# A change to a kernel

A Trainium2 kernel in raw Bass. Each change is traced through the code before it is run; then its result is given, and at the end why.

## The inputs

From the reference program:

~~~python
D_MODEL = 1024
BATCH = 1
SEQ = 256
DEPTH = 2
HEAD_DIM = 64
MEM_DIM = D_MODEL // 4
MEM_HEADS = MEM_DIM // HEAD_DIM
MEM_LEN = 256
FOX_DIM = D_MODEL - MEM_DIM
FOX_HEADS = FOX_DIM // HEAD_DIM
CONV_DIM = D_MODEL - MEM_DIM
CONV_WIDTH = 31
Q_BLOCK = 128
D_FF = ((8 * D_MODEL // 3 + 127) // 128) * 128
N_EXPERTS = 8
TOP_K = 2
EXPERT_FF = 7 * D_MODEL // 2
EXPERT_BLOCK = 128
N_FOX = (DEPTH + 1) // 2
N_CONV = DEPTH // 2
EPS = 1e-6
NEG_INF = -1e30
DEPTH_2 = 1
CHUNK = 64
N_DIFF_HEADS = 4
N_SB_HEADS = 8
DIFF_WIDTH = N_DIFF_HEADS * 2 * HEAD_DIM
SB_WIDTH = N_SB_HEADS * HEAD_DIM
MIX_WIDTH = DIFF_WIDTH + SB_WIDTH
IN_WIDTH = 3 * MIX_WIDTH
D_FF_2 = 4 * D_MODEL
ROPE_THETA = 10000.0
NORM_EPS = 1e-6
N_MOD = 6
_drawn_inputs = setup_inputs
def setup_inputs(seed=0):
    out = dict(first_inputs(seed))
    for name, value in second_inputs(seed + 1).items():
        if name != "x":
            out[name + "_2"] = value
    return out
def setup_inputs(seed=0):
    import zlib
    import numpy as np
    out = dict(_drawn_inputs(seed))
    spreads = {}
    factors = {'norm_mix': 3.631,
     'norm_mem': 8.0,
     'g_mq': 8.0,
     'g_mk': 8.0,
     'fox_g_q': 8.0,
     'fox_g_k': 7.895,
     'conv_b_in': 3.987,
     'conv_dw_b': 3.052,
     'conv_ln_g': 4.541,
     'conv_ln_b': 5.178,
     'ada_b_2': 3.416,
     'mix_norm_g_2': 8.0,
     'lambda_q1_2': 8.0,
     'lambda_k1_2': 8.0,
     'lambda_k2_2': 8.0,
     'diff_subln_g_2': 158.892,
     'ffn_norm_g_2': 18.603,
     'final_norm_g_2': 23.795}
    for name, (base, spread) in spreads.items():
        noise = np.random.default_rng([zlib.crc32(name.encode()), seed]).standard_normal(out[name].shape)
        drawn = base * np.exp(spread * noise) if base else spread * noise
        out[name] = __import__('jax').numpy.asarray(drawn.astype(out[name].dtype))
    for name, factor in factors.items():
        out[name] = (out[name] * factor).astype(out[name].dtype)
    return out
~~~

## The kernel

This version passes the check below. Parts that the changes do not touch are left out, as marked.

~~~python
from contextlib import ExitStack
import numpy as np
import concourse.bass as bass
from concourse import mybir
F32 = mybir.dt.float32
F32R = mybir.dt.float32r
I32 = mybir.dt.int32
U32 = mybir.dt.uint32
ALU = mybir.AluOpType
ACT = mybir.ActivationFunctionType
AX_X = mybir.AxisListType.X
P = 128
D = 1024
KT = D // P
T = 256
TT = T // P
# ... lines 17 to 21 left out
CONV = 768
CT = CONV // P
TAPS = 31
PAD = TAPS - 1
# ... lines 26 to 30 left out
E = 8
EFF = 3584
EFT = EFF // P
CAP = 128
EXTRA = 3
MAXBLK = E + EXTRA
# ... lines 37 to 44 left out
C_ID, C_HEAD, C_ONES = 0, P, 2 * P
C_EPS = 3 * P
C_ROT = C_EPS + 1
# ... lines 48 to 110 left out
def with_modulation(order):
    out, n = [], 0
    for name in order:
        out.append(name)
        if name[0] == "d" and n < ADA_UNITS:
            per = 3 if int(name[1:]) % 3 == 0 else 2
# ... lines 117 to 126 left out
UNITS = UNITS_A + UNITS_B
NUMBER = {name: n for n, name in enumerate(UNITS)}
SPLIT = [name for name in UNITS if not name.startswith("ada")]
POS = {name: p for p, name in enumerate(SPLIT)}
QK_UNITS = ["mk0", "mq0", "fq0", "fq1", "fq2", "fk0", "fk1", "fk2", "mk1", "mq1"]
U0 = len(UNITS_A)
POS0 = len([name for name in UNITS_A if name in POS])
# ... lines 134 to 140 stand in the diff
        self.fills, self.drains, self.at = [0] * 8, [0] * 8, {}
    def add(self, name, bank, own_signal=False, own_drain=False):
        assert name not in self.at, name
        self.at[name] = (bank, self.fills[bank] + 1, self.drains[bank])
        if not own_drain:
            self.drains[bank] += 1
        if not own_signal:
            self.fills[bank] += 1
def build(nc, x_dram, mem_dram, c_dram, cst_dram, cols_dram, main_dram, moe_dram, out):
    ctx = ExitStack()
    with ctx:
        def sb(name, shape, dt=F32):
            return ctx.enter_context(nc.sbuf_tensor(name, shape, dt))
        sems = {}
        def sem(name):
            if name not in sems:
                sems[name] = ctx.enter_context(nc.semaphore(name))
            return sems[name]
# ... lines 159 to 165 left out
        hT = sb("hT", [P, KT, T])
        big = sb("big", [P, 8192])
# ... lines 168 to 176 left out
        nmx = sb("nmx", [P, 3, TT])
        ssum = sb("ssum", [P, 3, TT])
        rsum = sb("rsum", [P, 3, TT])
        gq8 = sb("gq8", [P, 3])
        mod = sb("mod", [P, 48])
        gs = sb("gs", [P, 2, KT])
        lam = sb("lam", [P, 8])
        mx8 = sb("mx8", [P, TT, 8])
        ix8 = sb("ix8", [P, TT, 8], U32)
        lg = sb("lg", [P, TT, E])
# ... lines 187 to 192 stand in the diff
        pexp = sb("pexp", [P, 32])
        etab = sb("etab", [1, 16], I32)
        nbt = sb("nbt", [1, 2], I32)
        warm_out = sb("warm_out", [P, 12])
        def cc(at, n=P):
            return cst[:, at:at + n]
        ident, headones, ones, rot = cc(C_ID), cc(C_HEAD), cc(C_ONES), cc(C_ROT)
# ... lines 200 to 202 left out
        def view(at, a, b, base=None):
            return (big if base is None else base)[:, at:at + a * b].rearrange("p (a b) -> p a b", a=a)
# ... lines 205 to 207 left out
        mem0 = view(0, KT, T)
        x_sq = big[:, 6144:8192]
        upad = view(0, CT, PAD + T)
        cacc = view(1792, CT, T)
        abuf = view(3328, CT, T)
        mem1 = view(3328, KT, T)
        q1 = view(4864, 2, T)
        mkz1 = view(5376, MEM_HEADS, T)
        mv1 = view(6400, TT, MEM)
        c_row = big[:, 6400:6400 + D]
# ... lines 218 to 223 stand in the diff
        scat_b = big[:, 5632:5632 + T]
        sb_l = view(2048, 4, 3 * P)
        normed = view(0, KT, T, sqz)
        selh = sqz[:, 0:FOX_HEADS * P].rearrange("p (h m) -> p h m", h=FOX_HEADS)
        negc = sqz[:, FOX_HEADS * P:FOX_HEADS * P + T]
        xgh = flat(xh)[:, 0:KT * CAP].rearrange("p (a b) -> p a b", a=KT)
        xgl = flat(xl)[:, 0:KT * CAP].rearrange("p (a b) -> p a b", a=KT)
        sg = att_p
        sb_b = view(0, 4, 3 * P, sqz)
# ... lines 233 to 235 left out
        sb_a = att_flat[:, 768:1536].rearrange("p (a b) -> p a b", a=2)
        def pair_of(t, j):
            return t[:, 2 * j:2 * j + 2, :].rearrange("p a b -> p (a b)")
# ... lines 239 to 244 stand in the diff
        S.add("nsum0", 6)
        product("mk0", 0)
# ... lines 247 to 263 left out
        def add_maps(kinds):
            first = len(maps)
# ... lines 266 to 321 left out
        for j in range(4):
            S.add(f"ztok{j}", j)
        S.add("mcum", 5)
        S.add("krow", 4)
        for j in range(2):
            S.add(f"gather{j}", MOE_BANK[f"G{j}"][0], own_drain=True)
# ... lines 328 to 334 stand in the diff
        for j, name in enumerate(WIN):
            product(name, (1 + j) % 4)
# ... lines 337 to 364 left out
        def bank(name):
            return ps[:, S.at[name][0], :]
# ... lines 367 to 370 left out
        def wait_filled(eng, name):
            b, k, _ = S.at[name]
            eng.wait_ge(sem(f"filled{b}"), k)
        def wait_drained(eng, name):
            b, _, k = S.at[name]
            eng.wait_ge(sem(f"drained{b}"), k + 1)
# ... lines 377 to 382 left out
        def wait_done(eng, name, nb=None):
            eng.wait_ge(sem("unit_done"), past_moe(POS[name] + 1, nb))
        def wait_loaded(eng, n, nb=None):
# ... lines 386 to 404 left out
        def _(sp):
            def load(n, nb=None):
                if n >= RAW:
                    before = UNITS[n - RAW]
                    if before not in POS:
                        sp.wait_ge(sem("ada_done"), int(before[3:]) + 1)
                    elif n >= U0 + RAW or n < U0:
                        sp.wait_ge(sem("lo_ready"), past_moe(POS[before] + 1, nb))
                    else:
                        sp.wait_ge(sem("lo_ready"), past_moe(POS0 + n - U0 - RAW + 1, nb))
                src = main_dram[n:n + 1, :, :].rearrange("a p f -> p (a f)")
                sp.dma_start(raw[:, n % RAW, :], src).then_inc(sem(f"ring_loaded{n % RAW}"), 16)
            def load_expert(j, e):
                s = (U0 + j) % RAW
                src = moe_dram[e, j:j + 1, :, :].rearrange("a b p f -> p (a b f)")
                sp.dma_start(raw[:, s, :], src).then_inc(sem(f"ring_loaded{s}"), 16)
            load(0)
            sp.dma_start(flat(mem0), mem_dram).then_inc(sem("ld_mem"), 16)
            sp.dma_start(cst[:, 0:C_ROT], cst_dram[:, 0:C_ROT]).then_inc(sem("ld_cst"), 16)
            sp.dma_start(cols[:, :], cols_dram).then_inc(sem("ld_cols"), 16)
# ... lines 425 to 435 stand in the diff
            with sp.Fori(0, last) as i:
                e = sp.value_load(etab[0:1, bass.ds(i + 1, 1)], min_val=0, max_val=E - 1)
# ... lines 438 to 443 stand in the diff
                k = KT // 2 * half
                wait_raw(sp, "final", k + KT // 2 - 1)
                sp.dma_start(out[:, T * k:T * (k + KT // 2)],
                             sqz[:, T * k:T * (k + KT // 2)]).then_inc(sem("stored"), 16)
            sp.wait_ge(sem("stored"), 32)
        @block.gpsimd
        def _(pool):
            def zero_keys(keys, name):
                pool.memset(keys[:, :, :], 0.0).then_inc(sem(name), 1)
            def subtract_hi(name, src=normed):
                for k in range(POOL_TILES[name]):
                    wait_hi(pool, name, k)
                    pool.tensor_tensor(xl[:, k, :], src[:, k, :], xh[:, k, :].bitcast(F32),
                                       ALU.subtract).then_inc(sem("norm_lo_pool"), 1)
# ... lines 458 to 463 left out
            def normalise(rng):
                for a in rng:
                    w0, w1 = (P, 3 * P) if maps[a]["kind"] != "mem" else (T, 2 * T)
# ... lines 467 to 471 left out
            normalise(fox_maps)
            pool.wait_ge(sem("att_pv"), len(fox_maps))
# ... lines 474 to 480 stand in the diff
                pool.tensor_tensor(al[:, c % 2, :], sg[:, c % 2, :], ah[:, c % 2, :].bitcast(F32),
                                   ALU.subtract).then_inc(sem("hid_lo"), 1)
# ... lines 483 to 485 left out
                if name == f"u{FF0_CH - 1}":
                    subtract_hi("mem1")
# ... lines 488 to 495 stand in the diff
            normalise(diff_maps)
            sbm = cc(C_SBM)
# ... lines 498 to 511 left out
        def _(act):
            step = [0]
            def link(ins):
                step[0] += 1
                ins.then_inc(sem("act_step"), 1)
                act.wait_ge(sem("act_step"), step[0])
# ... lines 518 to 534 left out
            def square(src, dst, j):
                act.activation(dst[:, 512 * j:512 * j + 512], pair_of(src, j), ACT.Square).then_inc(sem("norm_sq"), 1)
# ... lines 537 to 747 left out
            for j in range(4):
                wait_filled(act, f"ztok{j}")
                act.activation(z_tok[:, j // 2, 512 * (j % 2):512 * (j % 2) + 512], bank(f"ztok{j}"),
                               ACT.Copy).then_inc(drained(f"ztok{j}"), 1)
            act.wait_ge(sem("gate_diff"), 1)
            act.activation(pexp[:, 0:2], pexp[:, 0:2], ACT.Exp).then_inc(sem("gate_exp"), 1)
            for j in range(2):
                wait_filled(act, f"gather{j}")
                act.activation(four_of(xgh, j), bank(f"gather{j}"), ACT.Copy).then_inc(sem("gather_hi"), 1)
            act.wait_ge(sem("moe_plan"), 2)
            nb = act.value_load(nbt[0:1, 0:1], min_val=E, max_val=MAXBLK)
            with act.Fori(0, nb) as i:
# ... lines 760 to 764 left out
                def turned_hi(c):
                    b, per, use = MOE_BANK[f"T{c}"]
                    act.wait_ge(sem(f"moe_filled{b}"), i * per + use + 1)
                    act.activation(ah[:, c % 2, :], ps[:, b, :], ACT.Copy).then_inc(sem("moe_hid_hi"), 1)
                for j, (kind, c, half) in enumerate(MOE_ORDER):
                    if kind == "g" and half == 1:
                        act.wait_ge(sem("unit_done"), i * MOE_UNITS + POS0 + j + 1)
                        act.activation(sg[:, c % 2, :], ps[:, 2 * (c % 2), :], ACT.Silu).then_inc(sem("moe_silu"), 1)
                    split_next(j)
                    if kind == "g" and half == 1 and c >= 1:
                        turned_hi(c - 1)
                    if (kind, c, half) == ("d", MOE_CH - 2, 1):
                        turned_hi(MOE_CH - 1)
                        for g in range(2):
# ... lines 779 to 784 stand in the diff
            warm(ACT.Sqrt)
            for j in range(4):
                wait_drained(act, f"scat{j}")
                square(hT, sqz, j)
# ... lines 789 to 799 left out
            for j in range(2):
                wait_done(act, f"sq{j}", nb)
                act.activation(pair_of(qT, 2 + j), bank(f"sq{j}"), ACT.Copy, scale=SCALE).then_inc(drained(f"sq{j}"), 1)
# ... lines 803 to 820 left out
            for j in range(2):
                for g in range(2):
                    wait_drained(act, f"pv{diff_maps[0] // 2 + 2 * j + g}")
                act.activation(att_pT[:, j, :], pair_of(qT, j), ACT.Square).then_inc(sem("sub_sq"), 1)
# ... lines 825 to 867 left out
        def _(pe):
            mm = nc.tensor.matmul
# ... lines 870 to 891 left out
            def head_sum(k):
                pe.wait_ge(sem("qk_sq"), k + 1)
                claim(pe, f"qsum{k}")
                mm(bank(f"qsum{k}"), headones, att_pT[:, k % 2, :], start=True, stop=True).then_inc(filled(f"qsum{k}"), 1)
# ... lines 896 to 925 left out
            def down(name, acc, c, last, count, nb=None):
# ... lines 927 to 930 left out
                pe.wait_ge(sem("hid_lo"), count)
# ... lines 932 to 944 left out
            mm(bank("lam")[:, 0:2], ones, lam[:, 0:2], start=True, stop=True).then_inc(filled("lam"), 1)
# ... lines 946 to 970 left out
            def attention(rng, meanwhile=None):
                n, a0 = len(rng), rng[0]
                for i in range(n + PV_LAG):
# ... lines 974 to 991 left out
                    if 0 <= i - PV_LAG < n:
# ... lines 993 to 1000 left out
                        last = m["kind"] != "diff" or a % 2 == 1
                        mm(o[:, 0:T], m["v"][0], pT[:, 0:T], start=not second, stop=False, skip_group_check=True)
                        if m["kind"] == "mem":
                            ins = mm(o[:, 0:T], m["v"][1], pT[:, T:2 * T], start=False, stop=last,
                                     skip_group_check=True)
                        else:
                            ins = mm(o[:, P:T], m["v"][1], pT[:, T:T + P], start=False, stop=last,
                                     skip_group_check=True)
# ... lines 1009 to 1052 left out
            for c in range(CT):
                if c < CT_PE:
                    wait_drained(pe, f"conv{c}")
                else:
                    pe.wait_ge(sem("conv_tap"), DVE_TAPS - CT + c + 1)
# ... lines 1058 to 1066 left out
            for j in range(4):
                by_channels(f"co{j}", ready=(lambda k: pe.wait_ge(sem("conv_lo"), min(k + 1, CT))) if j == 0 else None)
# ... lines 1069 to 1079 left out
            mm(b[:, 0:E], tri, M[0], start=True, stop=True)
            mm(b[:, E:2 * E], ones, M[0], start=True, stop=False)
            mm(b[:, E:2 * E], tri, M[1], start=False, stop=True)
            mm(b[:, 2 * E:3 * E], ones, M[0], start=True, stop=False)
            mm(b[:, 2 * E:3 * E], ones, M[1], start=False, stop=True).then_inc(filled("mcum"), 1)
            by_token(3)
            def as_rows(name, src):
                claim(pe, name)
                for a in range(2):
                    for t in range(TT):
# ... lines 1090 to 1097 stand in the diff
                        ins = mm(psum[:, CAP * c:CAP * c + CAP], z_tok[:, t, P * (4 * j + c):P * (4 * j + c) + P],
                                 sel[:, t, :], start=(t == 0), stop=(t == TT - 1))
                return ins
            for j in range(4):
                wait_drained(pe, f"ztok{j}")
            pe.wait_ge(sem("moe_sel"), TT)
# ... lines 1104 to 1117 stand in the diff
            with pe.Fori(0, nb) as i:
                def unit(j, k):
                    p = POS0 + j
                    pe.wait_ge(sem("lo_ready"), i * MOE_UNITS + p + 1)
                    return [w[:, p % SPL, :].rearrange("p (k n) -> p k n", k=k) for w in (wh, wl)]
                def spare(use):
                    b, per, at = MOE_BANK[use]
                    pe.wait_ge(sem(f"moe_drained{b}"), i * per + at + 1)
                    return ps[:, b, :], sem(f"moe_filled{b}")
                def spare_drained(use):
                    b, per, at = MOE_BANK[use]
                    pe.wait_ge(sem(f"moe_drained{b}"), i * per + at + 2)
                def turned(c):
                    pe.wait_ge(sem("moe_prod"), i * MOE_CH + c + 1)
                    psum, done = spare(f"T{c}")
# ... lines 1133 to 1141 stand in the diff
                        pe.wait_ge(sem(f"moe_drained{b}"), i * len(MOE_USES[b]) + 1)
                    if kind in "gu":
                        b = 2 * (c % 2) + (kind == "u")
                        w = unit(j, 4)
                        for k in range(4):
                            x = [t[:, 4 * half + k, :] for t in (xgh, xgl)]
                            ins = exact(ps[:, b, :], x, (w[0][:, k, :], w[1][:, k, :]), half == 0 and k == 0,
                                        half == 1 and k == 3)
                    else:
                        w = unit(j, 2)
                        if half == 0:
                            spare_drained(f"T{c}")
                            if c == 0:
                                pe.wait_ge(sem("moe_y"), i * 2 + 1)
                                for b in (4, 5):
                                    pe.wait_ge(sem(f"drained{b}"), before_moe[b])
                        for k in range(2):
                            s = slice(P * (2 * half + k), P * (2 * half + k) + P)
                            for o in range(2):
                                n = slice(512 * o, 512 * o + 512)
                                ins = exact(ps[:, 4 + o, :], (ah[:, c % 2, s], al[:, c % 2, s]),
                                            (w[0][:, k, n], w[1][:, k, n]), c == 0 and half == 0 and k == 0,
                                            c == MOE_CH - 1 and half == 1 and k == 1)
# ... lines 1165 to 1187 stand in the diff
                if name[1] == "v":
                    by_tokens(name, nb)
                else:
                    by_channels(name, nb, arriving("mix2") if j == 0 else None)
                if 1 <= j <= 4:
                    wait_drained(pe, ROPED[j - 1])
                    claim(pe, f"rot{j - 1}")
                    mm(bank(f"rot{j - 1}"), rot, att_pT[:, (j - 1) % 2, :], start=True,
# ... lines 1196 to 1200 left out
            def sb_scores(i):
# ... lines 1202 to 1204 left out
                mm(s[:, T:T + P], k[:, P:T], q[:, P:T], start=True, stop=True).then_inc(filled(f"sbs{i}"), 1)
            for i in (*pair(0), *pair(1)):
                sb_scores(i)
            for j in range(2):
                pe.wait_ge(sem("sub_sq"), j + 1)
                claim(pe, f"sub{j}")
                mm(bank(f"sub{j}"), ones, att_pT[:, j, :], start=True, stop=True).then_inc(filled(f"sub{j}"), 1)
            for g in range(SB_PAIRS + 1):
                for i in pair(g):
# ... lines 1214 to 1218 left out
                    mm(x[:, T:T + P], sufx, m[:, T:T + P], start=True, stop=True,
                       skip_group_check=True).then_inc(filled(f"sbx{i}"), 1)
                for i in pair(g + 2):
                    sb_scores(i)
                for i in pair(g - 1):
# ... lines 1224 to 1229 left out
                    mm(o[:, P:T], v[1], sb_a[:, i % 2, T:T + P], start=False, stop=True,
                       skip_group_check=True).then_inc(sem("sb_pv"), 1)
# ... lines 1232 to 1245 left out
        def _(dve):
            V = nc.vector
            step = [0]
            def link(ins):
                step[0] += 1
                ins.then_inc(sem("dve_step"), 1)
                dve.wait_ge(sem("dve_step"), step[0])
            def stt(out_, in0, scalar, in1, op0, op1):
                return V.scalar_tensor_tensor(out=out_, in0=in0, scalar=scalar, in1=in1, op0=op0, op1=op1)
# ... lines 1255 to 1285 left out
            def norm_shifted(name, gain, scale, at):
                for k in range(KT + 2):
# ... lines 1288 to 1290 left out
                    if k >= 2:
                        t = k - 2
                        wait_hi(dve, name, t)
                        stt(xl[:, t, :], normed[:, t, :], mod[:, at + t:at + t + 1], xh[:, t, :].bitcast(F32), ALU.add,
                            ALU.subtract).then_inc(sem("norm_lo_dve"), 1)
# ... lines 1296 to 1336 left out
            stt(lsf[:, 0, :, :], lsf[:, 0, :, :], 0.0, lsf[:, 1, :, :], ALU.min,
                ALU.subtract).then_inc(sem("fox_logf"), 1)
            split_after("mq0")
            for j in range(6):
                split_after(UNITS_A[3 + j])
                if j == 0:
                    qk_scale("mq0", [(qT[:, 6:8, :], 0, P, gq8[:, 1:2])])
                    wait_lo(dve, "x")
                    V.tensor_copy(selh, ident[:, 0:FOX_HEADS].unsqueeze(2).broadcast_to([P, FOX_HEADS, P])).then_inc(
# ... lines 1346 to 1406 left out
            def residual(name, j):
                h2 = pair_of(hT, j)
                V.tensor_tensor(h2, h2, bank(name), ALU.add).then_inc(drained(name), 1)
# ... lines 1410 to 1419 left out
            def modulation(j):
# ... lines 1421 to 1425 left out
                for o in range(2):
                    ins = V.scalar_tensor_tensor(out=w[:, o, :], in0=w[:, o, :], scalar=1.0, in1=c_row, op0=ALU.mult,
# ... lines 1428 to 1451 left out
            stt(gs[:, 0, :], mod[:, 8:16], 1.0, gains(V_MIX2), ALU.add, ALU.mult)
            stt(gs[:, 1, :], mod[:, 32:40], 1.0, gains(V_FFN2), ALU.add, ALU.mult).then_inc(sem("gs_ready"), 1)
            wait_drained(dve, "lam")
            link(V.tensor_tensor(lam[:, 5:6], lam[:, 3:4], lam[:, 2:3], ALU.subtract))
            link(V.tensor_scalar(lam[:, 6:7], lam[:, 5:6], LAMBDA_INIT, None, ALU.subtract))
            link(V.tensor_scalar(lam[:, 7:8], col(V_SUB), 1.0 - LAMBDA_INIT, None, ALU.mult))
            split_after("mk1")
            norm_lo("mix1")
            split_after("mv1")
            dve.wait_ge(sem("keys1_zeroed"), 1)
# ... lines 1462 to 1467 stand in the diff
                    V.tensor_tensor(upad[:, 2 * j - 6:2 * j - 4, PAD:PAD + T], abuf[:, 2 * j - 6:2 * j - 4, :],
                                    cacc[:, 2 * j - 6:2 * j - 4, :], ALU.mult).then_inc(sem("glu"), 1)
# ... lines 1470 to 1473 left out
            def convolve(first, last):
                for n in range(first, last):
                    tap, c = n // (CT - CT_PE), CT_PE + n % (CT - CT_PE)
# ... lines 1477 to 1480 left out
                    else:
                        dve.wait_ge(sem("conv_tap"), n - (CT - CT_PE) + 1)
# ... lines 1483 to 1493 left out
            for c in range(CT):
                V.tensor_tensor(cacc[:, c, :], cacc[:, c, :], rn[:, :], ALU.subtract).then_inc(sem("ln_centred"), 1)
# ... lines 1496 to 1524 left out
            marks = plan_f[:, 0, :]
            V.tensor_tensor(marks, oh[:, 0, :, :].rearrange("p a b -> p (a b)"),
                            oh[:, 1, :, :].rearrange("p a b -> p (a b)"), ALU.add).then_inc(sem("moe_marks"), 1)
            V.tensor_tensor(pexp[:, 0:2].unsqueeze(2), mx8[:, :, 1:2], mx8[:, :, 0:1],
                            ALU.subtract).then_inc(sem("gate_diff"), 1)
# ... lines 1530 to 1533 left out
            V.tensor_copy(plan_f[:, 2, 0:E], bank("mcum")[:, 2 * E:3 * E]).then_inc(drained("mcum"), 1)
# ... lines 1535 to 1547 left out
            link(V.tensor_tensor(two(9), two(8), plan_f[:, 7, 0:E].unsqueeze(1).broadcast_to([P, TT, E]), ALU.mult))
            link(V.tensor_tensor(plan_f[:, 10, :], plan_f[:, 9, :], pos, ALU.add))
            link(V.tensor_scalar(plan_f[:, 11, 0:E], ei, float(CAP), None, ALU.mult))
            link(V.tensor_tensor(two(12), two(10), plan_f[:, 11, 0:E].unsqueeze(1).broadcast_to([P, TT, E]), ALU.add))
            for a in range(2):
                r = plan_f[:, 13 + a, :].rearrange("p (a b) -> p a b", a=TT)
                link(V.tensor_tensor(r, oh[:, a, :, :], two(12), ALU.mult))
                ins = V.tensor_reduce(kcol[:, a, :], r, AX_X, ALU.add)
                if a == 0:
# ... lines 1557 to 1579 stand in the diff
            link(V.tensor_scalar(pexp[0:1, 16:16 + EXTRA], pexp[0:1, 16:16 + EXTRA], float(E - 1), None, ALU.min))
            V.tensor_copy(etab[0:1, 0:E], cst[0:1, C_EI:C_EI + E])
            V.tensor_copy(etab[0:1, E:E + EXTRA], pexp[0:1, 16:16 + EXTRA]).then_inc(sem("moe_plan"), 1)
            V.tensor_copy(nbt[0:1, 0:1], pexp[0:1, 8:9])
            V.tensor_scalar(nbt[0:1, 1:2], pexp[0:1, 8:9], -1.0, None, ALU.add).then_inc(sem("moe_plan"), 1)
            dve.wait_ge(sem("gate_exp"), 1)
            link(V.tensor_scalar(pexp[:, 2:4], pexp[:, 0:2], 1.0, None, ALU.add))
# ... lines 1587 to 1592 stand in the diff
                dve.wait_ge(sem("gather_hi"), j + 1)
                rest(four_of(xgl, j), bank(f"gather{j}"),
                     four_of(xgh, j)).then_inc(sem(f"moe_drained{MOE_BANK[f'G{j}'][0]}"), 1)
            wait_filled(dve, "grow")
            V.tensor_copy(krow[:, 2:4, :].rearrange("p a b -> p (a b)"), bank("grow")).then_inc(drained("grow"), 1)
# ... lines 1598 to 1604 stand in the diff
                def split_next(j):
                    n, p = U0 + j + SPL, POS0 + j + SPL
                    dve.wait_ge(sem("hi_ready"), i * MOE_UNITS + p + 1)
                    rest(wl[:, p % SPL, :], raw[:, n % RAW, :], wh[:, p % SPL, :]).then_inc(sem("lo_ready"), 1)
                def turned_lo(c):
# ... lines 1610 to 1620 stand in the diff
                        dve.wait_ge(sem("moe_silu"), i * MOE_CH + c + 1)
                        V.tensor_tensor(sg[:, c % 2, :], sg[:, c % 2, :], ps[:, 2 * (c % 2) + 1, :],
                                        ALU.mult).then_inc(sem("moe_prod"), 1)
# ... lines 1624 to 1642 stand in the diff
                            b = MOE_BANK[f"G{g}"][0]
                            dve.wait_ge(sem("gather_hi"), i * 2 + 2 + g + 1)
                            rest(four_of(xgl, g), ps[:, b, :], four_of(xgh, g)).then_inc(sem(f"moe_drained{b}"), 1)
            for j in range(4):
                wait_filled(dve, f"scat{j}")
                residual(f"scat{j}", j)
# ... lines 1649 to 1697 left out
            for g in range(SB_PAIRS):
# ... lines 1699 to 1704 left out
                for i in pair(g):
                    if i >= 4:
                        dve.wait_ge(sem("sb_exp"), i - 3)
                    stt(sb_b[:, i % 4, :], bank(f"sbs{i}")[:, 0:3 * P], 0.0, sb_l[:, i % 4, :], ALU.min,
                        ALU.subtract).then_inc(drained(f"sbs{i}"), 1)
# ... lines 1710 to 1712 left out
                stt(qT[:, g, :], qT[:, g, :], lam[:, 7:8], r, ALU.mult, ALU.mult).then_inc(sem("sub_out"), 1)
                for i in pair(g):
                    wait_filled(dve, f"sbx{i}")
                    wait_drained(dve, f"sbs{i}")
                    V.tensor_tensor(sb_b[:, i % 4, :], sb_b[:, i % 4, :], bank(f"sbx{i}")[:, 0:3 * P],
                                    ALU.subtract).then_inc(drained(f"sbx{i}"), 1)
# ... lines 1719 to 1764 left out
def main_units(A):
    fox, kv, win = A["fox_w_in"][0], A["w_mem_kv"], A["w_in_2"][0]
    by_name = {}
    def put(prefixes, units):
        per = len(units) // len(prefixes)
# ... lines 1770 to 1792 left out
    for j, (kind, c, half) in enumerate(MOE_ORDER):
# ... lines 1794 to 1806 left out
    for at, name in ((V_MIX, "norm_mix"), (V_MEM, "norm_mem"), (V_FFN, "norm_ffn"), (V_CB, "conv_b_in"),
                     (V_DWB, "conv_dw_b"), (V_LNG, "conv_ln_g"), (V_LNB, "conv_ln_b"), (V_MIX2, "mix_norm_g_2"),
                     (V_FFN2, "ffn_norm_g_2"), (V_FIN2, "final_norm_g_2"), (V_SUB, "diff_subln_g_2"),
                     (V_ADA, "ada_b_2"), (V_TAP, "conv_dw")):
        put(at, A[name])
    for at, name in ((V_FGQ, "fox_g_q"), (V_FGK, "fox_g_k"), (V_GMQ, "g_mq"), (V_GMK, "g_mk")):
# ... lines 1813 to 1832 left out
        drams.append(nc.dram_tensor(name, a.shape, F32, kind="ExternalInput").ap())
# ... lines 1834 to 1838 left out
~~~

## The check

Each version is built for the chip and then run in the instruction-level simulator with its race detector on. The run must end, and the outputs must be finite and agree with the reference within bounds. A version can fail by a data race, a semaphore race, a deadlock, NaN or inf, wrong values, a read of memory that it has not written, or a refusal by the build. The simulator fills memory that was never written with NaN and refuses most reads of bytes that still belong to an earlier tile.

## Change 1, to the kernel above

~~~diff
--- before.py
+++ after.py
@@ -134,7 +134,7 @@
 MOE_ORDER = [(name[0], int(name[1:]), half) for name in ffn_order(MOE_CH, ("g", "u"), "d") for half in range(2)]
 MOE_UNITS = len(MOE_ORDER)
 assert MOE_UNITS % RAW == 0 and MOE_UNITS % SPL == 0
-MOE_USES = {6: ["T0", "S2", "T2", "T4", "T6", "G1"], 7: ["S0", "S1", "T1", "S3", "T3", "T5", "G0"]}
+MOE_USES = {6: ["T0", "T2", "T4", "T6", "G1"], 7: ["T1", "T3", "T5", "G0"]}
 MOE_BANK = {use: (b, len(uses), j) for b, uses in MOE_USES.items() for j, use in enumerate(uses)}
 class Sessions:
     def __init__(self):
@@ -187,6 +187,11 @@
         ixf = sb("ixf", [P, TT, 2])
         oh = sb("oh", [P, 2, TT, E])
         plan_f = sb("plan_f", [P, 16, 16])
+        kidx = sb("kidx", [P, 2, TT], U32)
+        yidx = sb("yidx", [P, 2, TT], U32)
+        kept = sb("kept", [P, 2, TT])
+        gkept = sb("gkept", [P, 2, TT])
+        kfl = sb("kfl", [P, 2, TT])
         lt8 = sb("lt8", [P, E, E])
         kcol = sb("kcol", [P, 2, TT])
         gcol = sb("gcol", [P, 2, TT])
@@ -218,6 +223,11 @@
         diag = view(6912, DIAG_RING, P)
         z_tok = view(0, TT, D)
         y_tok = big[:, 2048:3072]
+        x_blk = big[:, 3072:4096]
+        zeros = big[:, 0:D]
+        upad_flat = big[:, 0:CT * (PAD + T)]
+        y_got = [view(0, TT, D), view(5888, TT, D)]
+        y_kept = y_got[0]
         krow = view(4096, 4, T)
         sel = view(5120, TT, CAP)
         scat = big[:, 5376:5376 + T]
@@ -239,6 +249,10 @@
         def four_of(t, j):
             return t[:, 4 * j:4 * j + 4, :].rearrange("p a b -> p (a b)")
         ps = ctx.enter_context(nc.psum_tensor("ps", [P, 8, 512], F32))
+        x_rows = nc.dram_tensor("x_rows", (MAXBLK + 1, P, D), F32).ap()
+        y_rows = nc.dram_tensor("y_rows", (MAXBLK + 1, P, D), F32).ap()
+        x_by_row = x_rows.rearrange("a p f -> (a p) f")
+        y_by_row = y_rows.rearrange("a p f -> (a p) f")
         S = Sessions()
         def product(name, b):
             S.add(name, b, own_signal=True)
@@ -328,7 +342,7 @@
         S.add("grow", 5)
         before_moe = list(S.drains)
         for j in range(4):
-            S.add(f"scat{j}", 4 + j)
+            S.add(f"scat{j}", (6, 7, 4, 5)[j])
         S.add("nsum5", 0)
         ROPED = ("dq0", "dq1", "dk0", "dk1")
         WIN = UNITS_B[:12]
@@ -425,11 +439,18 @@
             sp.dma_start(flat(hT), x_dram).then_inc(sem("ld_x"), 16)
             for n in range(1, U0):
                 load(n)
+                if n == NUMBER["u2"]:
+                    sp.wait_ge(sem("upad_zeroed"), 1)
+                    sp.dma_start(x_rows.rearrange("a p f -> p a f"),
+                                 zeros.unsqueeze(1).broadcast_to([P, MAXBLK + 1, D])).then_inc(sem("x_rows_zeroed"), 16)
                 if n == 2:
                     sp.dma_start(cst[:, C_ROT:C_END], cst_dram[:, C_ROT:C_END]).then_inc(sem("ld_cst_rest"), 16)
             for j in range(MOE_UNITS):
                 sp.wait_ge(sem("lo_ready"), POS0 + j - RAW + 1)
                 load_expert(j, slice(0, 1))
+                if j == 20:
+                    sp.wait_ge(sem("x_scattered"), 16 * 2 * TT)
+                    sp.dma_start(x_blk, x_rows[1:2, :, :].rearrange("a p f -> p (a f)")).then_inc(sem("x_loaded"), 16)
             sp.wait_ge(sem("moe_plan"), 2)
             nb = sp.value_load(nbt[0:1, 0:1], min_val=E, max_val=MAXBLK)
             last = sp.value_load(nbt[0:1, 1:2], min_val=E - 1, max_val=MAXBLK - 1)
@@ -438,6 +459,15 @@
                 for j in range(MOE_UNITS):
                     sp.wait_ge(sem("lo_ready"), i * MOE_UNITS + POS0 + MOE_UNITS + j - RAW + 1)
                     load_expert(j, bass.ds(e, 1))
+                    if j == 12:
+                        sp.wait_ge(sem("moe_y"), i * 2 + 3)
+                        sp.dma_start(y_rows[bass.ds(i, 1), :, :].rearrange("a p f -> p (a f)"),
+                                     y_tok).then_inc(sem("y_stored"), 16)
+                    if j == 20:
+                        b, per, use = MOE_BANK["G1"]
+                        sp.wait_ge(sem(f"moe_filled{b}"), i * per + use + 1)
+                        sp.dma_start(x_blk, x_rows[bass.ds(i + 2, 1), :, :].rearrange("a p f -> p (a f)")).then_inc(
+                            sem("x_loaded"), 16)
             for n in range(U0, len(UNITS)):
                 load(n, nb)
             for half in range(2):
@@ -474,7 +504,7 @@
             pool.dma_start(big[:, 3328:3328 + KT * T], mem_dram).then_inc(sem("ld_mem1"), 16)
             pool.dma_start(c_row, c_dram.broadcast_to([P, D])).then_inc(sem("ld_c"), 16)
             zero_keys(mkz1, "keys1_zeroed")
-            pool.memset(upad[:, :, 0:PAD], 0.0).then_inc(sem("upad_zeroed"), 1)
+            pool.memset(upad_flat, 0.0).then_inc(sem("upad_zeroed"), 1)
             subtract_hi("ffn0")
             def hidden_lo(c, count):
                 pool.wait_ge(sem("hid_hi"), count)
@@ -488,8 +518,35 @@
             subtract_hi("mix1")
             normalise(mem_maps)
             wait_done(pool, "co3")
-            pool.memset(y_tok, 0.0).then_inc(sem("moe_y"), 1)
-            pool.memset(scat, 0.0).then_inc(sem("moe_scat"), 1)
+            pool.memset(y_tok[:, 0:1], 0.0).then_inc(sem("moe_y"), 1)
+            pool.memset(x_blk[:, 0:1], 0.0).then_inc(sem("y_stored"), 1)
+            for j in range(4):
+                wait_drained(pool, f"ztok{j}")
+            pool.wait_ge(sem("x_rows_zeroed"), 16)
+            pool.wait_ge(sem("moe_rows"), 1)
+            for a in range(2):
+                for t in range(TT):
+                    pool.indirect_dma_start(x_by_row, bass.IndirectOffsetOnAxis(kidx[:, a, t:t + 1], 0), z_tok[:, t, :],
+                                            None).then_inc(sem("x_scattered"), 16)
+            pool.wait_ge(sem("moe_plan"), 2)
+            last = pool.value_load(nbt[0:1, 1:2], min_val=E - 1, max_val=MAXBLK - 1)
+            pool.wait_ge(sem("x_scattered"), 16 * 2 * TT)
+            pool.wait_ge(sem("moe_kept"), 2)
+            pool.wait_ge(sem("y_stored"), last * 16 + 1)
+            for t in range(TT):
+                for a in range(2):
+                    pool.indirect_dma_start(y_got[a][:, t, :], None, y_by_row,
+                                            bass.IndirectOffsetOnAxis(yidx[:, a, t:t + 1], 0)).then_inc(
+                                                sem(f"y_got{t}"), 16)
+            for t in range(TT):
+                pool.wait_ge(sem(f"y_got{t}"), 32)
+                pool.tensor_scalar(y_got[0][:, t, :], y_got[0][:, t, :], gkept[:, 0, t:t + 1], None,
+                                   ALU.mult).then_inc(sem("y_gated"), 1)
+                pool.tensor_scalar(y_got[1][:, t, :], y_got[1][:, t, :], gkept[:, 1, t:t + 1], None,
+                                   ALU.mult).then_inc(sem("y_gated"), 1)
+                pool.wait_ge(sem("y_gated"), 2 * t + 2)
+                pool.tensor_tensor(y_kept[:, t, :], y_got[0][:, t, :], y_got[1][:, t, :],
+                                   ALU.add).then_inc(sem("y_kept"), 1)
             for j in range(4):
                 wait_drained(pool, f"scat{j}")
             zero_keys(kz, "keys_zeroed")
@@ -779,6 +836,7 @@
                             b, per, use = MOE_BANK[f"G{g}"]
                             act.wait_ge(sem(f"moe_filled{b}"), i * per + use + 1)
                             act.activation(four_of(xgh, g), ps[:, b, :], ACT.Copy).then_inc(sem("gather_hi"), 1)
+                act.wait_ge(sem("y_stored"), i * 16 + 1)
                 for g in range(2):
                     act.activation(y_tok[:, 512 * g:512 * g + 512], ps[:, 4 + g, :],
                                    ACT.Copy).then_inc(sem("moe_y"), 1)
@@ -1090,8 +1148,6 @@
                         ins = mm(bank(name)[:, T * a + P * t:T * a + P * t + P],
                                  src[:, a, t:t + 1].broadcast_to([P, P]), ident, start=True, stop=True)
                 ins.then_inc(filled(name), 1)
-            pe.wait_ge(sem("moe_keys"), 1)
-            as_rows("krow", kcol)
             def gather(psum, j):
                 for c in range(4):
                     for t in range(TT):
@@ -1104,14 +1160,23 @@
             for j in range(2):
                 claim(pe, f"gather{j}")
                 gather(bank(f"gather{j}"), j).then_inc(filled(f"gather{j}"), 1)
+            as_rows("krow", kcol)
             pe.wait_ge(sem("moe_plan"), 2)
             nb = pe.value_load(nbt[0:1, 0:1], min_val=E, max_val=MAXBLK)
             pe.wait_ge(sem("moe_gates"), 2)
             as_rows("grow", gcol)
+            def tokens_of_earlier_blocks(psum, j):
+                for c in range(2):
+                    o = 2 * j + c
+                    for t in range(TT):
+                        at = T * c + P * t
+                        mm(psum[:, at:at + P], y_kept[:, t, P * o:P * o + P], ident, start=(c == 0 and t == 0), stop=False,
+                           skip_group_check=True)
             def scatter(psum, j):
                 for c in range(2):
                     o = 2 * j + c
-                    ins = mm(psum[:, T * c:T * c + T], y_tok[:, P * o:P * o + P], scat, start=True, stop=True)
+                    ins = mm(psum[:, T * c:T * c + T], y_tok[:, P * o:P * o + P], scat, start=False, stop=True,
+                             skip_group_check=True)
                 return ins
             for b in (0, 1, 2, 3, 6, 7):
                 pe.wait_ge(sem(f"drained{b}"), before_moe[b])
@@ -1133,9 +1198,12 @@
                     for f in range(4):
                         ins = pe.transpose(psum[:, P * f:P * f + P], sg[:, c % 2, P * f:P * f + P], ident)
                     ins.then_inc(done, 1)
-                def scattered(j):
-                    psum, done = spare(f"S{j}")
-                    scatter(psum, j).then_inc(done, 1)
+                def next_rows(g):
+                    psum, done = spare(f"G{g}")
+                    for f in range(4):
+                        at = 512 * g + P * f
+                        ins = pe.transpose(psum[:, P * f:P * f + P], x_blk[:, at:at + P], ident)
+                    ins.then_inc(done, 1)
                 for j, (kind, c, half) in enumerate(MOE_ORDER):
                     if j < 2:
                         b = MOE_BANK[f"G{half}"][0]
@@ -1165,23 +1233,21 @@
                     ins.then_inc(sem("unit_done"), 1)
                     if (kind, half) == ("g", 1) and c >= 1:
                         turned(c - 1)
-                    if (kind, half) == ("u", 1) and c < 4:
-                        if c == 0:
-                            pe.wait_ge(sem("moe_y"), i * 2 + 1)
-                            pe.wait_ge(sem("moe_scat"), i + 1)
-                        scattered(c)
                     if (kind, c, half) == ("d", MOE_CH - 2, 1):
                         turned(MOE_CH - 1)
-                        pe.wait_ge(sem("moe_sel"), i * TT + 2 * TT)
+                        pe.wait_ge(sem("x_loaded"), i * 16 + 16)
                         for g in range(2):
-                            psum, done = spare(f"G{g}")
-                            gather(psum, g).then_inc(done, 1)
-            pe.wait_ge(sem("moe_y"), nb * 2 + 1)
-            pe.wait_ge(sem("moe_scat"), nb + 1)
+                            next_rows(g)
             for b in (6, 7):
                 pe.wait_ge(sem(f"moe_drained{b}"), nb * len(MOE_USES[b]) + 1)
-            for j in range(4):
+            pe.wait_ge(sem("y_kept"), TT)
+            for j in range(4):
+                if j == 2:
+                    pe.wait_ge(sem("moe_y"), nb * 2 + 1)
                 claim(pe, f"scat{j}")
+                tokens_of_earlier_blocks(bank(f"scat{j}"), j)
+            pe.wait_ge(sem("moe_scat"), 1)
+            for j in range(4):
                 scatter(bank(f"scat{j}"), j).then_inc(filled(f"scat{j}"), 1)
             norm_sum(5)
             for j, name in enumerate(WIN):
@@ -1462,6 +1528,7 @@
             keys("mk1", mkz1, 0, col(V_GMK + 1))
             split_after("mq1")
             dve.wait_ge(sem("upad_zeroed"), 1)
+            dve.wait_ge(sem("x_rows_zeroed"), 16)
             for j in range(6):
                 if j >= 3:
                     wait_drained(dve, f"ci{j}")
@@ -1557,23 +1624,17 @@
                     link(ins)
             ins.then_inc(sem("moe_keys"), 1)
             iota = cc(C_IOTA, CAP)
-            def select(count, first=False):
-                if not first:
-                    dve.wait_ge(sem("keys_moved"), count)
-                for t in range(TT):
-                    V.tensor_scalar(sel[:, t, :], iota, kcol[:, 0, t:t + 1], None,
-                                    ALU.is_equal).then_inc(sem("sel_half"), 1)
-                dve.wait_ge(sem("sel_half"), count * TT + TT)
-                for t in range(TT):
-                    stt(sel[:, t, :], iota, kcol[:, 1, t:t + 1], sel[:, t, :], ALU.is_equal,
-                        ALU.add).then_inc(sem("moe_sel"), 1)
-                dve.wait_ge(sem("moe_sel"), count * TT + TT)
-                V.tensor_scalar(kcol[:, :, :], kcol[:, :, :], -float(CAP), None, ALU.add).then_inc(sem("keys_moved"), 1)
             dve.wait_ge(sem("moe_keys"), 1)
-            wait_filled(dve, "krow")
-            select(0, first=True)
-            link(V.tensor_tensor(plan_f[0:1, 15, 0:E], plan_f[0:1, 5, 0:E], plan_f[0:1, 4, 0:E], ALU.add))
-            link(V.tensor_scalar(pexp[0:1, 8:9], plan_f[0:1, 15, E - 1:E], float(E), None, ALU.add))
+            for t in range(TT):
+                V.tensor_scalar(sel[:, t, :], iota, kcol[:, 0, t:t + 1], None,
+                                ALU.is_equal).then_inc(sem("sel_half"), 1)
+            dve.wait_ge(sem("sel_half"), TT)
+            for t in range(TT):
+                stt(sel[:, t, :], iota, kcol[:, 1, t:t + 1], sel[:, t, :], ALU.is_equal,
+                    ALU.add).then_inc(sem("moe_sel"), 1)
+            V.tensor_copy(kidx[:, :, :], kcol[:, :, :]).then_inc(sem("moe_rows"), 1)
+            link(V.tensor_tensor(plan_f[:, 15, 0:E], plan_f[:, 5, 0:E], plan_f[:, 4, 0:E], ALU.add))
+            link(V.tensor_scalar(pexp[:, 8:9], plan_f[:, 15, E - 1:E], float(E), None, ALU.add))
             link(V.tensor_tensor(lt8[0:1, 0:EXTRA, :], plan_f[0:1, 15, 0:E].unsqueeze(1).broadcast_to([1, EXTRA, E]),
                                  cst[0:1, C_XI:C_XI + EXTRA * E].rearrange("p (a b) -> p a b", a=EXTRA), ALU.is_le))
             link(V.tensor_reduce(pexp[0:1, 16:16 + EXTRA], lt8[0:1, 0:EXTRA, :], AX_X, ALU.add))
@@ -1587,6 +1648,11 @@
             V.reciprocal(gcol[:, 0, :], pexp[:, 2:4]).then_inc(sem("moe_gates"), 1)
             dve.wait_ge(sem("moe_gates"), 1)
             V.tensor_tensor(gcol[:, 1, :], gcol[:, 0, :], pexp[:, 0:2], ALU.mult).then_inc(sem("moe_gates"), 1)
+            link(V.tensor_scalar(pexp[:, 9:10], pexp[:, 8:9], -1.0, float(CAP), ALU.add, ALU.mult))
+            link(V.tensor_scalar(kept[:, :, :], kcol[:, :, :], pexp[:, 9:10], None, ALU.is_lt))
+            V.tensor_tensor(gkept[:, :, :], gcol[:, :, :], kept[:, :, :], ALU.mult).then_inc(sem("moe_kept"), 1)
+            link(V.tensor_tensor(kfl[:, :, :], kcol[:, :, :], kept[:, :, :], ALU.mult))
+            V.tensor_copy(yidx[:, :, :], kfl[:, :, :]).then_inc(sem("moe_kept"), 1)
             wait_filled(dve, "krow")
             V.tensor_copy(krow[:, 0:2, :].rearrange("p a b -> p (a b)"), bank("krow")).then_inc(drained("krow"), 1)
             for j in range(2):
@@ -1598,7 +1664,10 @@
             wait_drained(dve, "krow")
             wait_drained(dve, "grow")
             sid = cst[:, C_SID:C_SID + 1]
-            dve.wait_ge(sem("moe_scat"), 1)
+            link(V.tensor_scalar(krow[:, 0:2, :], krow[:, 0:2, :], pexp[:, 9:10], None, ALU.subtract))
+            link(stt(scat, krow[:, 0, :], sid, krow[:, 2, :], ALU.is_equal, ALU.mult))
+            link(stt(scat_b, krow[:, 1, :], sid, krow[:, 3, :], ALU.is_equal, ALU.mult))
+            V.tensor_tensor(scat, scat, scat_b, ALU.add).then_inc(sem("moe_scat"), 1)
             dve.wait_ge(sem("moe_plan"), 2)
             nb = dve.value_load(nbt[0:1, 0:1], min_val=E, max_val=MAXBLK)
             with dve.Fori(0, nb) as i:
@@ -1610,11 +1679,6 @@
                     b = MOE_BANK[f"T{c}"][0]
                     dve.wait_ge(sem("moe_hid_hi"), i * MOE_CH + c + 1)
                     rest(al[:, c % 2, :], ps[:, b, :], ah[:, c % 2, :]).then_inc(sem(f"moe_drained{b}"), 1)
-                def add_tokens(s):
-                    b, per, use = MOE_BANK[f"S{s}"]
-                    dve.wait_ge(sem(f"moe_filled{b}"), i * per + use + 1)
-                    h2 = pair_of(hT, s)
-                    V.tensor_tensor(h2, h2, ps[:, b, :], ALU.add).then_inc(sem(f"moe_drained{b}"), 1)
                 for j, (kind, c, half) in enumerate(MOE_ORDER):
                     if (kind, half) == ("u", 1):
                         dve.wait_ge(sem("unit_done"), i * MOE_UNITS + POS0 + j + 1)
@@ -1624,19 +1688,6 @@
                     split_next(j)
                     if (kind, half) == ("g", 1) and c >= 1:
                         turned_lo(c - 1)
-                    if (kind, half) == ("u", 1) and c < 4:
-                        add_tokens(c)
-                    if (kind, c, half) == ("g", 3, 0):
-                        select(i + 1)
-                    if (kind, c, half) == ("g", 4, 0):
-                        stt(scat, krow[:, 0, :], sid, krow[:, 2, :], ALU.is_equal, ALU.mult).then_inc(sem("scat_half"), 1)
-                        stt(scat_b, krow[:, 1, :], sid, krow[:, 3, :], ALU.is_equal,
-                            ALU.mult).then_inc(sem("scat_half"), 1)
-                        dve.wait_ge(sem("scat_half"), i * 3 + 2)
-                        V.tensor_scalar(krow[:, 0:2, :], krow[:, 0:2, :], -float(CAP), None,
-                                        ALU.add).then_inc(sem("scat_half"), 1)
-                        dve.wait_ge(sem("scat_half"), i * 3 + 3)
-                        V.tensor_tensor(scat, scat, scat_b, ALU.add).then_inc(sem("moe_scat"), 1)
                     if (kind, c, half) == ("d", MOE_CH - 2, 1):
                         turned_lo(MOE_CH - 1)
                         for g in range(2):
~~~

### Trace

1. Hunks in order:
 - `MOE_USES` loses S0 to S3: bank 6 is T0,T2,T4,T6,G1 (5 uses), bank 7 is T1,T3,T5,G0 (4).
 - New [P,2,TT] tiles `kidx`, `yidx`, `kept`, `gkept`, `kfl`.
 - New views `x_blk` 3072:4096, `zeros` 0:1024, `y_got` at 0 and 5888.
 - DRAM `x_rows`, `y_rows` of 12 blocks.
 - `scat{j}` moves to banks 6,7,4,5.
 - SP zeroes `x_rows`, loads `x_blk`, stores `y_tok`.
 - Pool zeroes all of `upad`, scatters token rows, gathers and gates result rows.
 - ACT waits on `y_stored`.
 - PE delays `krow`, transposes `x_blk` instead of selecting, and opens the four scat banks with `y_kept`.
 - DVE waits on `x_rows_zeroed`, selects once, builds indices and `scat` once, and drops `add_tokens`.

2. Bank ring. `spare` waits for `i * per + at + 1`; the initial `rest` of the gathers gives each `moe_drained` its 1. Block 0, bank 6: T0 waits 1, T2 2, T4 3, T6 4, G1 5; block 1 T0 waits 6, and five drains have happened since. Bank 7: T1 1, T3 2, T5 3, G0 4; block 1 T1 waits 5. PE runs T0 to T5 after g1 to g6, then T6, G0, G1, which matches list order. The final wait `nb * len + 1` matches.

3. Zeroing. `upad_flat` is 6*286 = 1716 columns, covering `zeros`. It newly reaches tile 6 of `mem0` (1536:1792). Is `mem0` dead? Pool is past `att_pv` for all fox maps, long after the first memory norm, whose products read `xh`/`xl`. The hidden lines of that norm are not shown, but the old strided memset already hit tiles 0 to 5. DVE writes `upad` only after `upad_zeroed` and `x_rows_zeroed` 16, so the DMA's read of `zeros` is finished. SP waits for `upad_zeroed` after loading u2; Pool needs only fox attention, whose units precede the FFN. No cycle.

4. Scatter. Keys are e*CAP+pos plus the overflow shift. 512 assignments allow at most 3 experts above 128, so keys stay below 1408 and `x_rows` has 1536 rows. `kidx` is copied after `moe_keys` and signalled by `moe_rows`; Pool also waits for the four z_tok drains and `x_rows_zeroed`. Keys are unique, so no index repeats. Four DMAs share `x_scattered`, but every wait asks for the total, 64, so a mixture of partial increments cannot pass.

5. `x_blk`. First load: block 1, after 64. Trip i: wait for G1 of block i (`i*5+5`), load block i+2. PE in block i waits `i*16+16`: block 0 needs 16, block 1 needs 32, block nb-1 needs 16nb. SP gives 1 + (nb-1) loads. The largest index is 9+2 = 11, inside 12. G0 is issued before G1 and matmuls complete in order, so the reload cannot overtake a read. The transpose of columns 512g+128f lands at 128f, the layout that `gather` gives.

6. `y_tok`. `moe_y` starts at 1; block i raises it to 2i+3, where SP stores. ACT waits `i*16+1`: 1 in block 0, 17 in block 1, 16(nb-1)+1 in the last. SP runs nb-1 trips, so the last value is reachable. Store i+1 needs ACT's copy, which needed store i to be complete, so partial increments never mix. SP reaches j=12 of block i+1 without needing ACT's end of block i+1. No deadlock.

7. Could the Pool memset of `x_blk[:,0:1]`, which raises `y_stored` by 1, race with SP's first load? No semaphore from that memset reaches SP; the order runs through Pool's queue: memset, then waits, then indirect DMAs generated by that same engine, then `x_scattered`. The Trainium skill's GPSIMD page warns that consecutive Pool instructions do not synchronise the Q7 cores, so this is the weakest order in the change. The DMA page also asks for a semaphore at 0 before its first DMA use, and here it is 1; every wait is nevertheless for the full 16k+1. Both remain residual doubts, with no printed line that turns them into a failure. The old `cacc` readers are closed by `wait_done(pool, "co3")`.

8. Gather back. `kept` is key < (nb-1)*128; others use row 0 with gate 0. Blocks 0 to nb-2 are all stored before `last * 16 + 1`, so every row read is written and finite. `y_got[0]` overwrites `z_tok`: scatters are done (64), and PE's initial gathers precede `moe_y`, hence `y_stored`. `y_got[1]` is 5888:7936, starting exactly after `scat_b` (5632:5888); `c_row` and `diag` belong to earlier phases. `y_gated` waits 2 then 4, both reached.

9. DVE operands. `pexp[:,8:9]` now uses all partitions of `plan_f` 4 and 5. The totals come from a ones matmul on all partitions, and `plan_f[:,7]` is read on all; the lines writing 4 and 5 are left out. `gkept` reads `gcol[:,1]`, whose write is not waited on directly. Two linked instructions follow it on strict FIFO DVE, and their completion waits come after it; closed. `scat` needs krow-(nb-1)*128: krow is drained, then each linked step is waited on. PE has passed co3 by then, so `mkz1` is dead.

10. Removed waits. PE dropped `moe_keys` before `krow`; its `moe_sel` wait is later than `moe_keys`, and `kcol` is no longer changed. DVE's early `wait_filled(krow)` is gone, with one remaining before the copy. PE fills krow after the two gathers, which need ztok drains and sel only. No cycle.

11. Final accumulation. `start=True` only at c=0,t=0 clears the bank's bits; the other three 128-column regions have clear bits and overwrite. `scatter` then adds over all 512 columns with `start=False`, as the PSUM page's rule allows. Banks 6 and 7 are guarded by `moe_drained`, banks 4 and 5 by `moe_y` nb*2+1 at j=2 plus the earlier `drained` waits. `moe_scat` 1 covers `scat`. Each token's two results go to either `y_kept` or `scat`, never both. DVE adds each bank to `hT` once.

12. Weighing: counts, rows, bits and lifetimes all close. The riskiest new access is the first `x_blk` load against the Pool memset, closed only by Pool's order ahead of `x_scattered` 64; next come the all-partition `plan_f` rows with hidden writers. The forecast is a pass.

Verdict before the run: it passes the check (chance of passing: 77 in 100).

### Result

The version failed with a data race.

~~~text
RaceCondition: Single-core race (core 0)
WRITE(big) without proper synchronization with prior op WRITE(big) which is Pool instruction #92, but this WRITE is only synchronized with Pool instructions through #91. The current op is SDMA packets on HWDGE queue of SP (qSPDynamicHW) engines 0,1,2,3,4,5,6,7,8,9,10,11,12,13,14,15 (#113 on engine 0).
Prior Instruction I-1063 :  PL Memset out=[dt.float32@big_set+3072:[[8192, 128], [1, 1]]] mode=Const constant=0  update:S[y_stored]++1
Current Instruction I-268 :  SP DMACopy wait:S[x_scattered]>=64 out=[dt.float32@big_set+3072:[[8192, 128], [1, 1024]]] in=[dt.float32@x_rows_set+131072:[[1024, 128], [1, 1024]]] queue=qSPDynamicHW mode=Copy oob_is_err=True cce_op=AluOpType.bypass single_packet=False ant_dge_precooked=True  update:S[x_loaded]+=16
  Fil
~~~

## Trying a fix

Step 7 raised this as a doubt: Pool #92 is the `x_blk[:,0:1]` memset, and the SP load (I-268) waits only `x_scattered` 64, which proves Pool through #91. The memset signals `y_stored` alone, so SP must wait for its 1. The message is cut after "Fil".

~~~diff
--- before.py
+++ after.py
@@ -451,4 +451,5 @@
                 if j == 20:
                     sp.wait_ge(sem("x_scattered"), 16 * 2 * TT)
+                    sp.wait_ge(sem("y_stored"), 1)
                     sp.dma_start(x_blk, x_rows[1:2, :, :].rearrange("a p f -> p (a f)")).then_inc(sem("x_loaded"), 16)
             sp.wait_ge(sem("moe_plan"), 2)
~~~

`y_stored` reaches 1 only when the memset completes, so the load follows it, and later loads follow on SP. No count changes: SP's own stores, the only other increments, come after this wait. Pool signals before the scatters that SP already awaits, so no cycle arises. The remaining risk is a fault hidden behind this one, in the indirect gathers, the reuse of `big` or the `plan_f` rows with writers left out. Chance of passing: 80 in 100.

The patched version passed the check.

The run confirms that one wait for `y_stored` at 1 orders SP's first `x_blk` load after the memset; the patched version was not run on a chip. This cures the fault and keeps the whole change. It gives up only the load's freedom to start before the memset ends. In the cause, "which proves Pool through #91" goes beyond the message, which does not say which wait supplies that order.

## Why change 1 failed

The rule comes from the message: a DMA's write must be synchronised with the completion of the prior write to its bytes. The memset's place ahead of the scatters in Pool's program does not supply that, and here the scatters' own increments do not cover the memset, for which Pool had not waited before it issued them.

Before the change, SP wrote nothing to `big` in this phase, and each of Pool's two memsets there had its own signal, `moe_y` or `moe_scat`, awaited by its users.

On a chip, column 0 of `x_blk`, which is column 3072 of `big`, would be lost if the memset landed after the load. The Trainium skill's GPSIMD page says that later Pool work does not wait for all cores. Whether the memset could outlast the long waits and the scatters stays open, so harm is unclear (not run).

The trace in hindsight. Step 7 went wrong. It asked about exactly this pair and stated that "No semaphore from that memset reaches SP". It then let the pair go as a residual doubt, on "Pool's queue: memset, then waits, then indirect DMAs". That takes issue order for completion order, although the same step cites the warning that consecutive Pool instructions do not synchronise the cores. Step 12 repeated the error with "closed only by Pool's order ahead of `x_scattered` 64".

The printed code was enough. `x_scattered` is incremented by DMAs that read `z_tok` and write `x_rows`. The memset's increment of `y_stored` is first awaited by ACT at the end of block 0, by `act.wait_ge(sem("y_stored"), i * 16 + 1)`. SP's first load at `j == 20` stands before its loop and needs nothing that ACT does after that wait. The patched version adds the wait on SP itself.

Step 5 checked that load's counts and rows but not the earlier writers of its destination.

To carry over. When a Pool instruction writes bytes, even as a dummy memset that exists only to raise a semaphore, check that each later access to those bytes from another queue waits, directly or through a chain, on an increment that proves the write complete. The completion of a DMA issued later by the same Pool queue does not prove it if Pool has neither waited for that write nor drained before issuing the DMA.
